# A change to a kernel

A Trainium2 kernel in Tile. Each change is traced through the code before it is run; then its result is given, and at the end why.

## The inputs

From the reference program:

~~~python
D_MODEL = 1024
BATCH = 1
SEQ = 1024
DEPTH = 1
N_META = 16
GRID_W = 64
HEAD_DIM = 64
BLOCK = 128
A_HEADS = 4
B_HEADS = 8
NA_ROWS_MAX = 8
NA_COLS = 16
C_HEADS = 8
C_KV_HEADS = 2
WINDOW = 128
T5_BUCKETS = 32
T5_MAX_DIST = 128
D_FF = 2816
N_BRANCH = 3
BRANCH_W = 512
A_COLS = 3 * A_HEADS * 2 * HEAD_DIM
B_COLS = 3 * B_HEADS * HEAD_DIM
C_COLS = (C_HEADS + 2 * C_KV_HEADS) * HEAD_DIM
IN_COLS = A_COLS + B_COLS + C_COLS
EPS = 1e-6
NEG = -1e30
kernel_name = "hybrid_gated_diff_natten_swa_encoder"
_drawn_inputs = setup_inputs
def setup_inputs(seed: int = 0) -> dict:
    key = jax.random.key(seed)
    ks = jax.random.split(key, 24)
    f32 = jnp.float32
    D = D_MODEL
    def nrm(k, shape, scale):
        return jax.random.normal(k, shape, f32) * scale
    def gain(k, shape):
        return 1.0 + 0.05 * jax.random.normal(k, shape, f32)
    return {
        "x": nrm(ks[0], (BATCH, SEQ, D), 1.0),
        "meta_tokens": nrm(ks[1], (N_META, D), 1.0),
        "t5_table": nrm(ks[2], (T5_BUCKETS, A_HEADS + C_HEADS), 0.5),
        "norm_ffn1": gain(ks[3], (DEPTH, D)),
        "w_ffn1_in": nrm(ks[4], (DEPTH, D, 2 * D_FF), D ** -0.5),
        "w_ffn1_out": nrm(ks[5], (DEPTH, D_FF, D), D_FF ** -0.5),
        "norm_mix": gain(ks[6], (DEPTH, D)),
        "w_in": nrm(ks[7], (DEPTH, D, IN_COLS), D ** -0.5),
        "lambda_q1": nrm(ks[8], (DEPTH, HEAD_DIM), 0.1),
        "lambda_k1": nrm(ks[9], (DEPTH, HEAD_DIM), 0.1),
        "lambda_q2": nrm(ks[10], (DEPTH, HEAD_DIM), 0.1),
        "lambda_k2": nrm(ks[11], (DEPTH, HEAD_DIM), 0.1),
        "subln_gain": gain(ks[12], (DEPTH, 2 * HEAD_DIM)),
        "natten_rpb": nrm(ks[13], (DEPTH, B_HEADS, 2 * NA_ROWS_MAX - 1, 2 * NA_COLS - 1), 0.5),
        "sink_logits": nrm(ks[14], (DEPTH, C_HEADS), 0.5),
        "w_branch": nrm(ks[15], (DEPTH, N_BRANCH, BRANCH_W, D), BRANCH_W ** -0.5),
        "w_gate": nrm(ks[16], (DEPTH, N_BRANCH, D, D), D ** -0.5),
        "w_out": nrm(ks[17], (DEPTH, D, D), D ** -0.5),
        "norm_ffn2": gain(ks[18], (DEPTH, D)),
        "w_ffn2_in": nrm(ks[19], (DEPTH, D, 2 * D_FF), D ** -0.5),
        "w_ffn2_out": nrm(ks[20], (DEPTH, D_FF, D), D_FF ** -0.5),
        "final_norm": gain(ks[21], (D,)),
    }
def setup_inputs(seed=0):
    import zlib
    import numpy as np
    out = dict(_drawn_inputs(seed))
    spreads = {}
    factors = {'lambda_k1': 8.0,
     'lambda_q2': 8.0,
     'subln_gain': 3.041,
     'sink_logits': 72.43,
     'norm_ffn2': 3.164}
    for name, (base, spread) in spreads.items():
        noise = np.random.default_rng([zlib.crc32(name.encode()), seed]).standard_normal(out[name].shape)
        drawn = base * np.exp(spread * noise) if base else spread * noise
        out[name] = __import__('jax').numpy.asarray(drawn.astype(out[name].dtype))
    for name, factor in factors.items():
        out[name] = (out[name] * factor).astype(out[name].dtype)
    return out
~~~

## The kernel

This version passes the check below. Parts that the changes do not touch are left out, as marked.

~~~python
import math
from contextlib import ExitStack
import concourse.bass as bass
import concourse.tile as tile
from concourse import mybir
from concourse.masks import make_identity
from concourse._compat import with_exitstack
F32 = mybir.dt.float32
F32R = mybir.dt.float32r
AF = mybir.ActivationFunctionType
ALU = mybir.AluOpType
P = 128
D = 1024
S = 1024
NM = 16
NT = S + NM
KT = D // P
DFF = 2816
NHT = DFF // P
EPS = 1e-6
BIG = 1e30
REL_A = 2064
REL_C = 512
REL_M = 160
NVEC = REL_A + REL_C + REL_M
WB = 128
W1 = NT // 4
W2 = S // 4
SLOT = (0, 1, 3, 4, 5, 6, 2)
class Trunk:
    def __init__(self, ctx, tc, a):
        self.ctx, self.tc, self.nc, self.a = ctx, tc, tc.nc, a
        self.rr = 0
    def setup(self):
        nc, tc, ctx, a = self.nc, self.tc, self.ctx, self.a
        self.cp = ctx.enter_context(tc.tile_pool(name="cp", bufs=1))
        self.pp = ctx.enter_context(tc.tile_pool(name="pp", bufs=1, space=bass.MemoryType.PSUM))
        self.dr = ctx.enter_context(tc.tile_pool(name="dr", bufs=1, space=bass.MemoryType.DRAM))
        cp = self.cp
        self.ident = cp.tile([P, P], F32, name="ident")
        make_identity(nc, self.ident)
        self.ones = cp.tile([P, P], F32, name="ones")
        nc.vector.memset(self.ones, 1.0)
        self.o1024 = cp.tile([P, 2], F32, name="o1024")
# ... lines 45 to 52 stand in the diff
        nc.vector.memset(self.zero16, 0.0)
        self.onec = cp.tile([P, NM], F32, name="onec")
        nc.vector.memset(self.onec, 1.0)
        self.R = cp.tile([P, NT], F32, name="R")
        self.gT = cp.tile([P, 25], F32, name="gT")
        self.g08 = cp.tile([P, 1], F32, name="g08")
        self.lamc = cp.tile([P, 2], F32, name="lamc")
        self.nsink = cp.tile([P, 8], F32, name="nsink")
        self.t15 = cp.tile([P, 8], F32, name="t15")
        self.h1d = self.dr.tile([KT, P, S], F32, name="h1d")
        self.h2t = self.dr.tile([8, P, D], F32, name="h2t")
        self.opd = self.dr.tile([3, 2, 7, P, 4 * W1], F32, name="opd")
        self.actd = self.dr.tile([NHT, P, S], F32, name="actd")
        self.optd = self.dr.tile([3, 2, 7, P, 1024], F32, name="optd")
        self.yd = self.dr.tile([12, P, S], F32, name="yd")
        self.gd = self.dr.tile([3 * KT, P, S], F32, name="gd")
        self.vecd = self.dr.tile([12, NVEC], F32, name="vecd")
        self.repA = self.dr.tile([P, 4 * REL_A], F32, name="repA")
        self.repC = self.dr.tile([P, 8 * (REL_C + REL_M)], F32, name="repC")
        self.rpbd = self.dr.tile([120, WB], F32, name="rpbd")
        self.repB = self.dr.tile([64, 120 * WB], F32, name="repB")
    BANKS = {"d": 1, "s": 3, "t": 3, "o": 1}
    DT = "stdstost"
    def ps(self, tag):
        return self.pp.tile([P, 512], F32, tag="ps_" + tag, name="ps_" + tag, bufs=self.BANKS[tag])
    def psd(self):
        tag = self.DT[self.rr % len(self.DT)]
        self.rr += 1
        return self.ps(tag)
    def copy_r(self, out, in_, scale=1.0):
        self.nc.scalar.activation(out, in_, AF.Copy, scale=scale)
# ... lines 84 to 88 left out
    def wcols(self, w, col, sub=None, raw=None):
        nc, wp = self.nc, self.wp
        if raw is None:
            raw = wp.tile([P, D], F32, tag="wr", name="wr", bufs=1)
# ... lines 93 to 96 left out
        H, L = (self.up.tile([P, 512], F32R, tag=tag, name=tag, bufs=4) for tag in ("wH", "wL"))
# ... lines 98 to 101 left out
    def dense(self, ps, W, XH, XL, c0, n, nk=KT):
        mm = self.nc.tensor.matmul
        order = self.KORD if nk == KT else range(nk)
        for i, k in enumerate(order):
            H, L = W[k // 4]
            ks = slice(k % 4 * P, (k % 4 + 1) * P)
            mm(ps[:, :n], H[:, ks], XH[k][:, c0:c0 + n], start=(i == 0), stop=False)
            mm(ps[:, :n], H[:, ks], XL[k][:, c0:c0 + n], start=False, stop=False)
            mm(ps[:, :n], L[:, ks], XH[k][:, c0:c0 + n], start=False, stop=(i == nk - 1))
    pre = {}
    def ahead(self, W, col, chunks, tags):
        for (c0, n), tag in zip(chunks, tags):
            self.pre[col, c0] = ps = self.ps(tag)
            self.dense(ps, W, self.uh, self.ul, c0, n)
    def proj(self, box, col, c0, n):
        ps = self.pre.pop((col, c0), None)
        if ps is None:
            ps = self.dps()
            self.dense(ps, box["W"], self.uh, self.ul, c0, n)
        return ps
    def wfirst(self, col):
        W = self.W0.pop(col, None)
        return self.wcols(self.w_in, col, self.sub_pool) if W is None else W
    def new_u(self):
        self.uh = [self.up.tile([P, NT], F32R, tag=f"uh{k}", name=f"uh{k}") for k in range(KT)]
        self.ul = [self.up.tile([P, NT], F32R, tag=f"ul{k}", name=f"ul{k}") for k in range(KT)]
    def split_u(self, k, h, gcol, c0, n):
        g = self.gT[:, gcol + k:gcol + k + 1]
        self.nc.scalar.activation(self.uh[k][:, c0:c0 + n], h, AF.Copy, scale=g)
# ... lines 131 to 137 stand in the diff
            grp = [blocks[i]]
            while i + len(grp) < len(blocks) and len(grp) < 3 and blocks[i + len(grp)][2] == P and grp[0][2] == P:
                grp.append(blocks[i + len(grp)])
            n = grp[0][2]
            w = n * len(grp)
# ... lines 143 to 160 stand in the diff
        while i < len(blocks):
            b, n = blocks[i][0], blocks[i][2]
            k = 1
            while i + k < len(blocks) and blocks[i + k][2] == n:
                k += 1
            cs = slice(b, b + k)
# ... lines 167 to 175 stand in the diff
        for i, n in enumerate(("norm_ffn1", "norm_mix", "norm_ffn2")):
            nc.scalar.dma_start(out=cs[8 * i:8 * i + 8], in_=a[n][0].rearrange("(k p) -> k p", p=P))
        nc.scalar.dma_start(out=cs[24:25], in_=a["subln_gain"])
        pg = self.psd()
        nc.tensor.transpose(pg[:, :25], cs[:25, :], self.ident[:25, :25])
        nc.vector.tensor_copy(self.gT, pg[:, :25])
        nc.vector.tensor_scalar_mul(self.g08, pg[:, 24:25], 1.0 - 0.2)
    def load_x(self, pool, hT, blocks):
        nc, a = self.nc, self.a
        for b, c0, n in blocks:
            p1, th, tl = self.slot_tags(pool, 1, 6 if b == 8 else b % 7)
            xt = p1.tile([P, D], F32, tag=tl, name="xt")
            src = a["meta_tokens"] if b == 8 else a["x"][0, b * P:(b + 1) * P, :]
            nc.sync.dma_start(out=xt[:n], in_=src)
            for kq in range(2):
                ps = self.psd()
                for k in range(4):
                    nc.tensor.transpose(ps[:, k * n:(k + 1) * n], xt[:n, (4 * kq + k) * P:(4 * kq + k + 1) * P],
                                        self.ident[:n, :n])
                src = ps[:, :4 * n].rearrange("p (k c) -> p k c", c=n)
                dst = hT[:, 4 * kq:4 * kq + 4, c0:c0 + n]
                if kq or 4 <= b < 8:
                    nc.scalar.copy(dst, src)
                else:
                    nc.vector.tensor_copy(dst, src)
            sq = p1.tile([P, D], F32, tag=th, name="sq0")
            st = pool.tile([P, 2], F32, tag="st", name="st", bufs=4)
            nc.scalar.activation(sq[:n], xt[:n], AF.Square, accum_out=st[:n, 0:1])
            nc.vector.tensor_scalar(out=st[:n, 0:1], in0=st[:n, 0:1], scalar1=1.0 / D, scalar2=EPS,
                                    op0=ALU.mult, op1=ALU.add)
            nc.gpsimd.tensor_tensor(out=st[:n, 1:2], in0=st[:n, 0:1], in1=self.mhalf[:n, 0:1], op=ALU.pow)
            self.rstd_rows(st, [(1, c0, n)], pool)
    BW = 384
    def bias_steps(self, pool):
        nc, a = self.nc, self.a
        def lam():
            lt = pool.tile([P, 4, 64], F32, tag="lt", name="lt")
            for i, n in enumerate(("lambda_q1", "lambda_k1", "lambda_q2", "lambda_k2")):
                nc.gpsimd.dma_start(out=lt[:, i, :], in_=a[n].broadcast_to([P, 64]))
            ls = pool.tile([P, 2], F32, tag="st", name="ls", bufs=4)
            for i in range(2):
                nc.vector.tensor_tensor_reduce(out=lt[:, 2 * i, :], in0=lt[:, 2 * i, :], in1=lt[:, 2 * i + 1, :],
                                               scale=1.0, scalar=0.0, op0=ALU.mult, op1=ALU.add,
                                               accum_out=ls[:, i:i + 1])
            le = pool.tile([P, 2], F32, tag="st", name="le", bufs=4)
            nc.scalar.activation(le, ls, AF.Exp)
# ... lines 222 to 252 left out
        def rpb():
            rt = pool.tile([120, WB], F32, tag="lt", name="rt")
            nc.vector.memset(rt, 0.0)
            nc.gpsimd.dma_start(out=rt[:, 48:79], in_=a["natten_rpb"][0].rearrange("h r c -> (h r) c"))
            nc.vector.tensor_scalar_mul(rt, rt, -1.0)
            nc.gpsimd.dma_start(out=self.rpbd, in_=rt)
# ... lines 259 to 262 left out
    def skew(self, rep, rows, row_w, off, dims):
        src = rep[0:1, 0:1]
        return bass.AP(tensor=src.tensor, offset=src.offset + off, ap=[[row_w - 1, rows]] + [list(d) for d in dims])
    def slot_tags(self, pool, b, i):
        z = self.zmap(b, i)
        if z is None:
# ... lines 269 to 280 left out
    def build_b(self, pool, bt, w, blk, h, gcol, c0, tags):
# ... lines 282 to 289 left out
        for q, t in ((0, b11), (1, b12), (3, b22), (2, b21)):
            hs = slice((q % 2) * w, (q % 2) * w + w)
            rs = slice(c0 + hs.start, c0 + hs.stop)
            for kk in range(4):
                k = kk + 4 * (q // 2)
                nc.vector.scalar_tensor_tensor(
                    out=t[:, kk * w:(kk + 1) * w], in0=h[:, k, hs], scalar=self.gT[:, gcol + k:gcol + k + 1],
                    in1=self.R[:, rs], op0=ALU.mult, op1=ALU.mult)
# ... lines 298 to 301 left out
        t2, t3, t4 = b11, b12, b21
        tt(out=t1, in0=b12, in1=b11, op=ALU.subtract)
        tt(out=t2, in0=b22, in1=t1, op=ALU.subtract)
        tt(out=t3, in0=b22, in1=b12, op=ALU.subtract)
        tt(out=t4, in0=t2, in1=b21, op=ALU.subtract)
        for i, src in ((2, t2), (3, t3), (4, t1), (6, b22), (5, t4)):
# ... lines 308 to 320 left out
    def station(self, pool, srcs, nk=4):
        nc = self.nc
        n = nk * P
        ra = self.up.tile([P, D], F32, tag="wr", name="ra")
        rb = pool.tile([P, D], F32, tag="wr2", name="rb")
        a11, a12, a21, a22 = raw = [r[:, o:o + n] for r in (ra, rb) for o in (0, 512)]
        for t, src in zip(raw, srcs):
            nc.sync.dma_start(out=t.rearrange("p (k c) -> p k c", c=P), in_=src)
        s1 = pool.tile([P, 512], F32, tag="s1", name="s1")[:, :n]
        s2 = pool.tile([P, 512], F32, tag="s2", name="s2")[:, :n]
        tt = nc.gpsimd.tensor_tensor
        def mats(i):
            if i == 0:
                tt(out=s1, in0=a21, in1=a22, op=ALU.add)
                tt(out=s2, in0=s1, in1=a11, op=ALU.subtract)
                tt(out=a21, in0=a11, in1=a21, op=ALU.subtract)
            src = (a11, a12, s2, a21, s1, a22, s2)[i]
            W = self.wsplit(src)
            if i == 2:
                tt(out=s2, in0=a12, in1=s2, op=ALU.subtract)
            return W
        return mats
    def products(self, mats, bts, w, nk, evac, after=None):
        mm = self.nc.tensor.matmul
        for i in range(7):
            H, L = mats(i)
            for b, bt in bts:
# ... lines 348 to 350 left out
                ps = self.psd()[:, :w]
                for x, (ks, (bH, bL), cs) in enumerate(sl):
                    mm(ps, H[:, ks], bH[:, cs], start=(x == 0), stop=False)
                    mm(ps, H[:, ks], bL[:, cs], start=False, stop=False)
                for x, (ks, (bH, bL), cs) in enumerate(sl):
                    mm(ps, L[:, ks], bH[:, cs], start=False, stop=(x == nk - 1))
                evac(b, i, ps)
            if after is not None:
                after(i)
    def vadd(self, out, a, b, op=ALU.add):
        self.nc.vector.tensor_tensor(out=out, in0=a, in1=b, op=op)
    def ffn_in(self, pool, w_in, bt, w, second, emit, after):
        nc = self.nc
        units = [(0, (0,)), (1, (0,)), (0, (1,)), (1, (1,))] + [(j, (0, 1)) for j in range(2, NHT)]
        for x, (j, blks) in enumerate(units):
# ... lines 366 to 395 left out
    def ffn_out(self, bt, w, srcs, build, groups, scratch, cview, done):
        nks = (4, 4, 3)
        for c, nk in enumerate(nks):
# ... lines 399 to 435 left out
    def ffn1(self, hT):
# ... lines 437 to 439 left out
        with tc.tile_pool(name="f1", bufs=1, reuse_waits="tile") as pool:
# ... lines 441 to 443 left out
            self.load_x(pool, hT, [(8, 0, NM)] + [(b, NM + P * b, P) for b in range(4)])
            self.build_b(pool, bt, w, 0, hT[:, :, 0:2 * w], 0, 0, ("oA0", "oT0", "e0"))
            acts = {}
            nxt = [[None] * 7, [None] * 7]
            def second():
                self.load_x(pool, hT, [(b, NM + P * b, P) for b in range(4, 8)])
                self.build_b(pool, bt, w, 1, hT[:, :, 2 * w:4 * w], 0, 2 * w, ("oA1", "oT1", "e1"))
            side = self.bias_steps(pool)
            def emit(j, b, g, u):
# ... lines 453 to 458 left out
                nc.vector.scalar_tensor_tensor(out=o[:, q:q + 2, :].rearrange("p i w -> p (i w)"), in0=g, scalar=0.5,
                                               in1=u, op0=ALU.mult, op1=ALU.mult)
                if j % 2 == 0:
                    return
                t = pool.tile([P, 4, w], F32, tag=f"oT{b}", name="tsum")
                self.tsums([t[:, i, :] for i in range(4)], *(o[:, i, :] for i in range(4)))
                c, kk = j // 8, (j // 2) % 4
                dst = self.opd[c, b][:, :, kk * w:(kk + 1) * w].rearrange("s p w -> p s w")
                nc.sync.dma_start(out=dst[:, 0, :], in_=o[:, 0, :])
                nc.sync.dma_start(out=dst[:, 1:3, :], in_=o[:, 2:4, :])
                nc.sync.dma_start(out=dst[:, 3:7, :], in_=t)
            def build(c, b, i, nk):
                return self.load_b(pool, b, i, w, self.opd[c, b, SLOT[i], :, :nk * w], nk)
            def after(i):
                for b in range(2):
                    nxt[b][i] = build(0, b, i, 4)
            self.ffn_in(pool, a["w_ffn1_in"][0], bt, w, second, emit, after)
            def srcs(c, n, nk):
                rows = w1o[8 * c * P:(8 * c + 2 * nk) * P, :].rearrange("(k i p) d -> i p k d", i=2, p=P)
                return [rows[i, :, :, m * P:(m + 1) * P] for m in (n, n + 4) for i in range(2)]
            ssum = pool.tile([P, NT], F32, tag="oA1", name="ssum")
            def square(m):
                if m == 0:
                    nc.scalar.activation(ssum, hT[:, m, :], AF.Square)
                    return
                sq = pool.tile([P, NT], F32, tag=f"oT{m // 4}", name="sq")
                nc.scalar.activation(sq, hT[:, m, :], AF.Square)
                (nc.vector if m % 4 == 3 else nc.gpsimd).tensor_add(ssum, ssum, sq)
            def done(n, b, i):
                if i == 6 and b and n < 3:
                    for m in (n, n + 4):
# ... lines 490 to 495 stand in the diff
            wv, wk = [self.wcols(self.w_in, c) for c in (1024, 512)]
            self.W0 = {1024: wv, 512: wk}
# ... lines 498 to 514 stand in the diff
    QCH = [(NM, 512), (NM + 512, 512)]
    VCH = [(0, 272), (272, 256), (528, 256), (784, 256)]
    def q_steps(self, col, box):
        nc, mp = self.nc, self.mp
        def step(i, c0, n):
            def f():
                if i == 0:
                    box["W"] = self.wcols(self.w_in, col, self.sub_pool)
                    box["q"] = mp.tile([P, 2, S], F32R, tag="q", name="q", bufs=2)
                T = box["q"]
                ps = self.proj(box, col, c0, n)
                t = mp.tile([P, 512], F32, tag="t", name="t", bufs=2)
                nc.vector.scalar_tensor_tensor(out=t, in0=ps, scalar=-0.125, in1=self.R[:, c0:c0 + n],
                                               op0=ALU.mult, op1=ALU.mult)
                cs = slice(c0 - NM, c0 - NM + n)
                self.copy_r(T[0:64, 0, cs], t[0:64])
                self.copy_r(T[64:128, 1, cs], t[64:128])
                self.sub(T[64:128, 0, cs], t[0:64], T[0:64, 0, cs].bitcast(F32))
                self.sub(T[0:64, 1, cs], t[64:128], T[64:128, 1, cs].bitcast(F32))
            return f
        return [step(i, c0, n) for i, (c0, n) in enumerate(self.QCH)]
    def k_steps(self, col, box, kind):
        nc, mp = self.nc, self.mp
        width = 1136 if kind == "C" else NT
        def step(i, c0, n):
            def f():
                if i == 0:
                    box["W"] = self.wfirst(col)
# ... lines 543 to 550 left out
                nc.vector.tensor_mul(t[:, :n], ps[:, :n], self.R[:, c0:c0 + n])
                if kind == "A":
                    pieces = [(t[:, :n], lambda z: z[:, c0:c0 + n])]
                elif kind == "B":
                    if i == 0:
                        pieces = [(t[:, 0:16], lambda z: z[:, 512:528]), (t[:, 16:272], lambda z: z[:, 0:256])]
                    else:
                        d0 = c0 - NM if i == 1 else c0
                        pieces = [(t[:, :n], lambda z: z[:, d0:d0 + n])]
                else:
                    off = 16 if i == 0 else 0
                    pieces = []
                    for b in (2 * i, 2 * i + 1):
                        pieces.append((t[:, off:off + P], lambda z, b=b: z[:, 144 * b:144 * b + P]))
                        off += P
                    if i == 0:
                        pieces.append((t[:, None, 0:16].broadcast_to([P, 7, 16]),
# ... lines 568 to 582 left out
        return [step(i, c0, n) for i, (c0, n) in enumerate(self.VCH)]
    def v_steps(self, col, box, kind):
        nc, mp = self.nc, self.mp
# ... lines 586 to 600 left out
        def step(i, c0, n):
            def f():
                if i == 0:
                    box["W"] = self.wfirst(col)
                    box["v"] = mp.tile([P, 9, 2 * P], F32R, tag="v", name="v", bufs=2)
                    if kind == "B":
                        box["vs"] = mp.tile([P, 4, 2 * P], F32R, tag="vs", name="vs", bufs=2)
                        box["mv"] = mp.tile([P, NM], F32, tag="mv", name="mv", bufs=1)
# ... lines 609 to 612 left out
                if kind == "B" and i >= 2:
                    nc.vector.tensor_mul(t[:, :n], ps[:, :n], self.R[:, c0:c0 + n])
                    tv = t[:, 256:416].rearrange("p (b c) -> p b c", c=80)
                    nc.vector.tensor_copy(tv[:, :, 0:64], t[:, :256].rearrange("p (b c) -> p b c", c=P)[:, :, 0:64])
                    nc.vector.tensor_copy(tv[:, :, 64:80], box["mv"][:, None, :].broadcast_to([P, 2, NM]))
# ... lines 618 to 625 left out
                nc.vector.tensor_mul(t[:, :n], ps[:, :n], self.R[:, c0:c0 + n])
                if kind == "B" and i == 0:
                    nc.vector.tensor_copy(box["mv"], t[:, 0:NM])
# ... lines 629 to 632 left out
                if i == 0:
                    pm = self.ps("t")
                    nc.tensor.transpose(pm[:NM, 0:P], t[:, 0:NM], self.ident)
                    split(v, pm, slice(8, 9), slice(0, NM), 1)
            return f
        return [step(i, c0, n) for i, (c0, n) in enumerate(self.VCH)]
    def gate_steps(self, br, n, box):
        nc, mp = self.nc, self.mp
        def step(i, c0, w):
            def f():
# ... lines 643 to 647 left out
                nc.vector.tensor_mul(t, ps, self.R[:, c0:c0 + w])
                nc.sync.dma_start(out=self.gd[br * KT + n, :, c0 - NM:c0 - NM + w], in_=t)
            return f
        return [step(i, c0, w) for i, (c0, w) in enumerate(self.QCH)]
    def scores(self, ps, q, s, qs, kh, kl, ks, n, koff=0):
# ... lines 653 to 656 left out
    def ttr(self, out, ps, bias, init, acc):
        self.nc.vector.tensor_tensor_reduce(out=out, in0=ps, in1=bias, scale=1.0, scalar=init, op0=ALU.add,
                                            op1=ALU.min, accum_out=acc)
    def cells(self, lst, rows, n):
        nc, mp = self.nc, self.mp
        pt = self.ps("t")
        for i, src in enumerate(lst):
            nc.tensor.transpose(pt[:rows, i * P:(i + 1) * P], src, self.ident)
# ... lines 665 to 667 left out
        self.copy_r(pH[:rows, :w], pt[:rows, :w])
        self.sub(pL[:rows, :w], pt[:rows, :w], pH[:rows, :w].bitcast(F32))
# ... lines 670 to 676 left out
    def unit_a(self, h):
        nc, mp = self.nc, self.mp
# ... lines 679 to 690 left out
        def smax(g, qi):
            def f():
# ... lines 693 to 697 left out
                for s in range(2):
                    e = mp.tile([P, NT], F32, tag="s", name="s", bufs=5)
                    for ci, (c0, n) in enumerate(((0, 348), (348, 348), (696, 344))):
# ... lines 701 to 703 left out
                        m = 3 * s + ci
                        self.ttr(e[:, c0:c0 + n], ps[:, :n], st["tb"][:, o:o + n],
                                 3e38 if ci == 0 else mx[:, m - 1:m], mx[:, m:m + 1])
                    nc.scalar.activation(e, e, AF.Exp, bias=mx[:, 3 * s + 2:3 * s + 3], scale=-1.0,
                                         accum_out=z[:, s:s + 1])
                    E.append(e)
# ... lines 710 to 713 left out
                nc.vector.scalar_tensor_tensor(out=E[0], in0=E[0], scalar=c[:, 0:1], in1=E[1],
                                               op0=ALU.mult, op1=ALU.add)
                st[qi] = E[0]
            return f
        def av(g, b):
            def f():
                v = bv["v"]
                if b == -1:
                    st["o"] = self.ps("o")
                    lst = [st[qi][:, 0:NM] for qi in range(2)]
                    rows = NM
                else:
                    lst = [st[qi][:, NM + (b + t) * P:NM + (b + t + 1) * P] for t in range(2) for qi in range(2)]
                    rows = P
                pH, pL = self.cells(lst, rows, len(lst))
                o = st["o"]
                def acc():
                    for t in range(len(lst) // 2):
                        kt = 8 if b == -1 else b + t
                        cs = slice(256 * t, 256 * t + 256)
                        first, last = b == -1, b == 6 and t == 1
                        mm = nc.tensor.matmul
                        mm(o[:, :256], v[:rows, kt, 0:P], pH[:rows, cs], start=first, stop=False)
                        mm(o[:, :256], v[:rows, kt, 0:P], pL[:rows, cs], start=False, stop=False)
                        mm(o[:, :256], v[:rows, kt, P:2 * P], pH[:rows, cs], start=False, stop=last)
                self.defer(acc)
            return f
        def norm(g):
            def f():
                self.defer(None)
                o = st["o"]
                sq = mp.tile([P, 256], F32, tag="sq", name="sq", bufs=2)
                nc.scalar.activation(sq, o[:, :256], AF.Square)
# ... lines 747 to 760 stand in the diff
            return f
        for g in range(4):
            if g % 2 == 0:
                steps.append(table(4 if g == 0 else 0))
            steps += [smax(g, 0), smax(g, 1)]
            steps += [av(g, b) for b in (-1, 0, 2, 4, 6)]
            steps.append(norm(g))
        return proj, steps
    def unit_b(self, t):
        nc, mp = self.nc, self.mp
        bq, bk, bv = {}, {}, {}
        proj = (self.v_steps(2560 + t * P, bv, "B") + self.k_steps(2048 + t * P, bk, "B")
                + self.q_steps(1536 + t * P, bq))
        steps = []
        st = {}
        def pos(b):
            return P * b + (NM if b >= 4 else 0)
        def table(s):
            def f():
                h = 2 * t + s
                tb = mp.tile([P, 1600], F32, tag="tb", name="tb", bufs=2)
                f3 = tb[:, :1024].rearrange("p (r y) -> p r y", y=64)
                base = h * 15 * WB + 63
                nc.sync.dma_start(out=f3[0:64, 0:15, :], in_=self.skew(
                    self.repB, 64, 120 * WB, base, [[WB, 15], [1, 64]]))
                nc.sync.dma_start(out=f3[64:128, 1:16, :], in_=self.skew(
                    self.repB, 64, 120 * WB, base, [[WB, 15], [1, 64]]))
                nc.gpsimd.memset(f3[0:64, 15:16, :], BIG)
                nc.gpsimd.memset(f3[64:128, 0:1, :], BIG)
                nc.gpsimd.tensor_tensor(out=f3, in0=f3, in1=self.cmask[:, None, :].broadcast_to([P, 16, 64]),
                                        op=ALU.add)
# ... lines 792 to 796 left out
        def smax(s, rp):
            def f():
                q, kh, kl = bq["q"], bk["kh"], bk["kl"]
                tb = st["tb"]
                if 2 <= rp <= 5:
                    sb = rp - 2
                    p0, nl = pos(sb), 512 - P * sb
                    segs = [(0, nl, 0, tb[:, 1024:1024 + nl]), (nl, NM, 576, self.zero16),
                            (nl + NM, 576 - nl, nl, tb[:, 1024 + nl:1600])]
                    width, cut = 592, (256, 384, 256, 336)[sb]
                elif rp < 2:
                    L = 7 - 2 * rp
                    p0, width, cut = 0, 528, 264
                    segs = [(0, 512, 0, tb[:, L * 64:L * 64 + 512]), (512, NM, 512, self.zero16)]
                else:
                    L = 15 - 2 * rp
                    p0, width, cut = 512, 528, 264
                    segs = [(0, NM, 512, self.zero16), (NM, 512, 0, tb[:, L * 64:L * 64 + 512])]
# ... lines 815 to 818 left out
                for b0, b1 in ((0, cut), (cut, width)):
                    ps = self.ps("s")
                    self.scores(ps, q, s, slice(rp * P, (rp + 1) * P), kh[:, s, :], kl, p0 + b0, b1 - b0)
                    for so, sn, dst, bias in segs:
                        lo, hi = max(so, b0), min(so + sn, b1)
                        if lo >= hi:
                            continue
                        self.ttr(e[:, dst + lo - so:dst + hi - so], ps[:, lo - b0:hi - b0],
                                 bias[:, lo - so:hi - so], 3e38 if np_ == 0 else mx[:, np_ - 1:np_],
                                 mx[:, np_:np_ + 1])
                        np_ += 1
                nc.scalar.activation(e[:, :width], e[:, :width], AF.Exp, bias=mx[:, np_ - 1:np_], scale=-1.0,
# ... lines 831 to 835 left out
        def av(s, g, part):
            def f():
# ... lines 838 to 848 left out
                if g in (0, 3):
# ... lines 850 to 858 left out
                    else:
                        pH, pL = self.cells([e[:, 512:528] for e in (e0, e1)], NM, 2)
                        acc(v[:NM, 8, vc], pH[:NM, :256], pL[:NM, :256], None, full, False, True)
# ... lines 862 to 880 left out
        def fin(s, g):
            def f():
                o = st["o"]
                r, x = slice(64 * s, 64 * s + 64), slice(64 - 64 * s, 128 - 64 * s)
                tmp = mp.tile([P, 256], F32, tag="sq", name="tmp", bufs=2)
# ... lines 886 to 890 left out
        for s in range(2):
            steps.append(table(s))
            for g in range(4):
                steps += [smax(s, 2 * g), smax(s, 2 * g + 1)]
                steps += [av(s, g, part) for part in range(3)]
                steps.append(fin(s, g))
        return proj, steps
    def unit_c(self, t, shared):
        nc, mp = self.nc, self.mp
# ... lines 900 to 909 left out
        def table():
            tb0 = mp.tile([P, 1600], F32, tag="tb", name="tb", bufs=2)
            tb = tb0[:, :1376].rearrange("p (h c) -> p h c", c=688)
            for i in range(2):
                h = 2 * t + i
                b = h * w
                for d0, n, off in ((0, P, b + 128), (144, P, b + 256), (288, P, b + 384),
                                   (416, P, b + 256), (544, NM, b + REL_C + 144), (560, P, b + 384)):
                    nc.sync.dma_start(out=tb[:, i, d0:d0 + n], in_=self.skew(self.repC, P, 8 * w, off, [[1, n]]))
                nc.gpsimd.tensor_scalar_mul(tb[:, i, P:P + NM], self.onec, self.t15[:, h:h + 1])
                nc.gpsimd.memset(tb[:, i, 272:288], BIG)
            st["tb"] = tb
        def smax(j):
            def f():
# ... lines 924 to 930 left out
                for i in range(2):
# ... lines 932 to 935 left out
                    nc.scalar.activation(e[:, i, :n], e[:, i, :n], AF.Exp, bias=mx[:, i:i + 1], scale=-1.0,
# ... lines 937 to 939 left out
                nc.scalar.activation(mx[:, 4:6], mx[:, 2:4], AF.Exp)
# ... lines 941 to 946 left out
        def av(j):
            def f():
# ... lines 949 to 952 left out
                blocks = [(b, 144 * (b - max(j - 1, 0))) for b in range(max(j - 1, 0), min(j + 1, 7) + 1)]
                groups = [blocks[0:2], blocks[2:3]] if len(blocks) == 3 else [blocks]
                first = True
                for grp in groups:
                    pH, pL = self.cells([e[:, i, c:c + P] for _, c in grp for i in range(2)], P, 0)
                    for x, (b, _) in enumerate(grp):
                        cs = slice(256 * x, 256 * x + 256)
                        mm(o[:, :256], v[:, b, vc], pH[:, cs], start=first, stop=False)
                        mm(o[:, :256], v[:, b, vc], pL[:, cs], start=False, stop=False)
                        first = False
                pH, pL = self.cells([e[:, i, P:P + NM] for i in range(2)], NM, 0)
                mm(o[:, :256], v[:NM, 8, vc], pH[:NM, :256], start=False, stop=False)
                mm(o[:, :256], v[:NM, 8, vc], pL[:NM, :256], start=False, stop=True)
                tmp = mp.tile([P, 256], F32, tag="sq", name="tmp", bufs=2)
                nc.scalar.copy(tmp[0:64], o[64:128, :256])
                if j % 2 == 0:
                    st["y"] = mp.tile([P, 256], F32, tag="y", name="y", bufs=2)
                y = st["y"]
                ys = slice(P * (j % 2), P * (j % 2) + P)
                nc.vector.tensor_add(y[0:64, ys], o[0:64, 0:128], tmp[0:64, 0:128])
                nc.vector.tensor_add(y[64:128, ys], o[0:64, 128:256], tmp[0:64, 128:256])
                if j % 2:
                    nc.sync.dma_start(out=self.yd[8 + t, :, P * (j - 1):P * (j + 1)], in_=y)
            return f
        steps.append(table)
        for j in range(8):
            steps += [smax(j), av(j)]
        return proj, steps
    def mixer(self):
        nc, a, tc = self.nc, self.a, self.tc
        with tc.tile_pool(name="mp", bufs=1, reuse_waits="tile") as mp:
# ... lines 984 to 990 stand in the diff
            self.dps = self.psd
            for f in units[0][0]:
                f()
            self.dps = lambda: self.ps("d")
            gates = [self.gate_steps(i // KT, i % KT, {}) for i in range(3 * KT)]
            gi = 0
            for i, (_, steps) in enumerate(units):
                fill = list(units[i + 1][0]) if i + 1 < len(units) else []
                for _ in range(self.GATES[i]):
                    fill += gates[gi]
                    gi += 1
                if i + 1 == len(units):
                    fill += [self.branch1_load] + self.branch0_steps()
                done = 0
                for k, f in enumerate(steps):
                    f()
                    want = (k + 1) * len(fill) // len(steps)
                    while done < want:
                        fill[done]()
                        done += 1
            self.W1 = self.wbranch(1, 0)
            self.merge()
    def load_y(self, i, H, L):
        raw = L[:, :S].bitcast(F32)
        self.nc.sync.dma_start(out=raw, in_=self.yd[i])
        self.copy_r(H[:, :S], raw)
        self.sub(L[:, :S], raw, H[:, :S].bitcast(F32))
    def wbranch(self, br, n):
        nc = self.nc
        raw = self.wp.tile([P, 512], F32, tag="wr", name="wr", bufs=1)
# ... lines 1021 to 1023 left out
    def branch0_steps(self):
        up = self.up
        box = {}
        self.mg = []
        def step(n, ci):
            def f():
                if n == 0 and ci == 0:
# ... lines 1031 to 1034 left out
                if ci == 0:
                    box["W"] = self.wbranch(0, n)
                    if n < 7:
                        self.mg.append(up.tile([P, S], F32, tag=f"ul{n}", name=f"mg{n}"))
                    else:
                        self.mg.append(self.mp.tile([P, S], F32, tag="s", name=f"mg{n}", bufs=5))
                ps = self.ps("dt"[ci])
                self.dense(ps, box["W"], box["H"], box["L"], 512 * ci, 512, nk=4)
                self.nc.scalar.copy(self.mg[n][:, 512 * ci:512 * ci + 512], ps)
            return f
        return [step(n, ci) for n in range(KT) for ci in range(2)]
    def branch1_load(self):
        mp = self.mp
# ... lines 1048 to 1056 left out
        mp = self.mp
# ... lines 1058 to 1065 left out
    def merge(self):
        nc, tc, mp = self.nc, self.tc, self.mp
        mg = self.mg
        tc.keep_in_program_order(nc.scalar.preload_act_table_set("sigmoid_and_others"))
# ... lines 1070 to 1074 left out
        for br in (1, 2):
            yH, yL = self.y1 if br == 1 else self.branch2_load()
            for n in range(KT):
# ... lines 1078 to 1081 left out
                W = self.W1 if br == 1 and n == 0 else self.wbranch(br, n)
                for ci in range(2):
                    cs = slice(512 * ci, 512 * ci + 512)
                    pb = self.psd()
                    self.dense(pb, W, yH, yL, 512 * ci, 512, nk=4)
# ... lines 1087 to 1090 left out
        for n in range(KT):
            self.ul.append(self.up.tile([P, NT], F32R, tag=f"ul{(n + 7) % 8}", name=f"ul{n}"))
        cols = [(n, 0, S) for n in range(6)] + [(n, 512 * ci, 512) for ci in range(2) for n in range(6, KT)]
        for n, c0, w in cols:
            cs = slice(c0, c0 + w)
            self.copy_r(self.uh[n][:, cs], mg[n][:, cs])
            self.sub(self.ul[n][:, cs], mg[n][:, cs], self.uh[n][:, cs].bitcast(F32))
    def out_proj(self, pool, hp, hT):
        nc, a = self.nc, self.a
        mh, ml = self.uh, self.ul
        ssum = None
        for ci in range(2):
            cs = slice(512 * ci, 512 * ci + 512)
            prev, ssum = ssum, (hp if ci else pool).tile([P, 512], F32, tag="ssum" if ci else "bh06", name="ssum")
            for n in range(KT):
                W = self.wcols(a["w_out"][0], n * P, raw=pool.tile([P, D], F32, tag="wr2", name="rb") if n % 2 else None)
                res = pool.tile([P, 512], F32, tag=("oA1", "e1")[n % 2], name="res")
                nc.sync.dma_start(out=res, in_=self.h1d[n][:, cs])
                ps = self.psd()
                self.dense(ps, W, mh, ml, 512 * ci, 512)
                nc.vector.tensor_add(hT[:, n, cs], ps, res)
                if n == 0:
                    nc.scalar.activation(ssum, hT[:, n, cs], AF.Square)
                else:
                    sq = pool.tile([P, 512], F32, tag="oT1", name="sq")
                    nc.scalar.activation(sq, hT[:, n, cs], AF.Square)
                    nc.vector.tensor_add(ssum, ssum, sq)
                if ci and n == 0:
                    self.token_half(pool, hT, prev, 0)
# ... lines 1120 to 1126 stand in the diff
        pt = self.ps("t")
        for i in range(4):
            nc.tensor.transpose(pt[:, i * P:(i + 1) * P], hT[:, n, (4 * ci + i) * P:(4 * ci + i + 1) * P], self.ident)
        nc.scalar.copy(tt, pt.rearrange("p (i c) -> p i c", c=P))
        nc.scalar.dma_start(out=self.h2t[4 * ci:4 * ci + 4, :, n * P:(n + 1) * P].rearrange("i p c -> p i c"), in_=tt)
    def ffn2(self, hp):
        nc, a, tc = self.nc, self.a, self.tc
        w = W2
        w2o = a["w_ffn2_out"][0]
        with tc.tile_pool(name="f2", bufs=1, reuse_waits="tile") as pool:
            hT = hp.tile([P, KT, S], F32, tag="h", name="h2T")
            ssum = self.out_proj(pool, hp, hT)
            bt = [[None] * 7, [None] * 7]
            self.zmap = lambda b, i: i if b else 7 if i == 4 else None
            self.build_b(pool, bt, w, 0, hT[:, :, 0:512], 16, NM, ("oA0", "oT0", "e0"))
            nxt = [[None] * 7, [None] * 7]
            def second():
                self.token_half(pool, hT, ssum, 1)
                self.build_b(pool, bt, w, 1, hT[:, :, 512:1024], 16, NM + 512, ("oA1", "oT1", "e1"))
            acts, wos = {}, {}
            side = [(n, ci) for ci in range(2) for n in range(KT)]
            def emit(j, b, g, u):
                if j > 2 and b == 0 and side:
                    self.token_major(pool, hT, *side.pop(0), "oA1")
                o = acts[b] = pool.tile([P, 512], F32, tag="oA0", name="act")
                nc.vector.scalar_tensor_tensor(out=o, in0=g, scalar=0.5, in1=u, op0=ALU.mult, op1=ALU.mult)
                nc.sync.dma_start(out=self.actd[j, :, 512 * b:512 * b + 512], in_=o)
                jj = 2 * (j // 2)
                if j % 2 == 0:
                    wos[b] = pool.tile([P, 4, w], F32, tag=("oT0", "oT1")[b], name="wo")
# ... lines 1157 to 1175 left out
            hacc = hp.tile([P, 8, D], F32, tag="h", name="hacc")
            for i in range(8):
                nc.sync.dma_start(out=hacc[:, i, :], in_=self.h2t[i])
            fn = pool.tile([P, D], F32, tag="oA0", name="fn")
            nc.gpsimd.dma_start(out=fn, in_=a["final_norm"].rearrange("(o d) -> o d", o=1).broadcast_to([P, D]))
            def srcs(c, n, nk):
                rows = self.actd[8 * c:8 * c + 2 * nk].rearrange("(k i) p t -> i p k t", i=2)
                return [rows[i, :, :, m * P:(m + 1) * P] for m in (n, n + 4) for i in range(2)]
            fst = {}
            def done(n, b, i):
# ... lines 1186 to 1189 left out
                first = i in (1, 4)
                if first:
                    fst[m] = pool.tile([P, 4], F32, tag="fst", name="fst", bufs=4)
                st = fst[m]
                sq = pool.tile([P, 512], F32, tag="oT1", name="fsq")
                nc.scalar.activation(sq, hacc[:, m, 512 * q:512 * q + 512], AF.Square, accum_out=st[:, q:q + 1])
                if first:
                    return
                nc.vector.tensor_add(st[:, 2:3], st[:, 0:1], st[:, 1:2])
                nc.vector.tensor_scalar(out=st[:, 2:3], in0=st[:, 2:3], scalar1=1.0 / D, scalar2=EPS,
                                        op0=ALU.mult, op1=ALU.add)
                nc.gpsimd.tensor_tensor(out=st[:, 3:4], in0=st[:, 2:3], in1=self.mhalf[:, 0:1], op=ALU.pow)
                for hh in range(2):
                    cs = slice(512 * hh, 512 * hh + 512)
                    h = hacc[:, m, cs]
                    nc.vector.scalar_tensor_tensor(out=h, in0=h, scalar=st[:, 3:4], in1=fn[:, cs],
                                                   op0=ALU.mult, op1=ALU.mult)
                    nc.sync.dma_start(out=a["out"][0, m * P:(m + 1) * P, cs], in_=h)
            self.pool = pool
            self.ffn_out(nxt, 512, srcs, build, lambda bt: [(0, bt)],
                         lambda b: [pool.tile([P, 512], F32, tag=t, name="ev") for t in ("e0", "e1", "oT0")],
                         lambda n, r, b, q: hacc[:, n + 4 * r, 512 * q:512 * q + 512], done)
    def run(self):
# ... lines 1213 to 1215 left out
        self.up = self.wp = self.ctx.enter_context(tc.tile_pool(name="up", bufs=1, reuse_waits="tile"))
        with tc.tile_pool(name="h1", bufs=1, side="right", reuse_waits="tile") as hp:
            self.ffn1(hp.tile([P, KT, NT], F32, tag="h", name="hT"))
        self.mixer()
        hp = self.ctx.enter_context(tc.tile_pool(name="h2", bufs=1, side="right", reuse_waits="tile"))
# ... lines 1221 to 1250 left out
def kernel(**inputs):
# ... lines 1252 to 1265 left out
    for i, (shape, dtype) in enumerate(_OUTS):
# ... lines 1267 to 1272 left out
~~~

## The check

Each version is built for the chip and then run in the instruction-level simulator with its race detector on. The run must end, and the outputs must be finite and agree with the reference within bounds. A version can fail by a data race, a semaphore race, a deadlock, NaN or inf, wrong values, a read of memory that it has not written, or a refusal by the build. The simulator fills memory that was never written with NaN and refuses most reads of bytes that still belong to an earlier tile. Tile gives a tile its slot at its first write; tiles of one tag take their slots in the order in which the code first writes them, while other ready work may be reordered; a deadlock over slots is found when the kernel is built.

## Change 1, to the kernel above

~~~diff
--- before.py
+++ after.py
@@ -45,8 +45,10 @@
         nc.vector.memset(self.o1024, 1.0 / D)
         self.epsc = cp.tile([P, 1], F32, name="epsc")
         nc.vector.memset(self.epsc, EPS)
-        self.epsp = cp.tile([P, 1], F32, name="epsp")
-        nc.vector.memset(self.epsp, EPS * P)
+        self.epsp = {}
+        for n in (P, D):
+            self.epsp[n] = cp.tile([P, 1], F32, name="epsp")
+            nc.vector.memset(self.epsp[n], EPS * n)
         self.mhalf = cp.tile([P, 16], F32, name="mhalf")
         nc.vector.memset(self.mhalf, -0.5)
         self.zero16 = cp.tile([P, NM], F32, name="zero16")
@@ -131,7 +133,7 @@
         self.nc.vector.scalar_tensor_tensor(
             out=self.ul[k][:, c0:c0 + n], in0=h, scalar=g, in1=self.uh[k][:, c0:c0 + n].bitcast(F32),
             op0=ALU.mult, op1=ALU.subtract)
-    def rstd_rows(self, r, blocks, pool, tag=None):
+    def rstd_rows(self, r, blocks, pool):
         nc = self.nc
         i = 0
         while i < len(blocks):
@@ -143,18 +145,17 @@
             dg = pool.tile([P, w], F32, tag="dg" if w <= P else "lt", name="dg", bufs=2 if w <= P else 1)
             for q, (b, c0, _) in enumerate(grp):
                 nc.vector.tensor_scalar_mul(dg[:n, q * n:(q + 1) * n], self.ident[:n, :n], r[:n, b:b + 1])
-            ps = self.ps(tag) if tag else self.psd()
+            ps = self.psd()
             nc.tensor.matmul(ps[:, :w], self.ones[:n, :], dg[:n, :w], start=True, stop=True)
             c0 = grp[0][1]
             nc.scalar.copy(self.R[:, c0:c0 + w], ps[:, :w])
             i += len(grp)
-    def stats_from_rows(self, rows, pool, blocks, base, tag=None, between=None):
+    def stats_from_rows(self, ssum, pool, blocks, base):
         nc = self.nc
-        ps = self.ps(tag) if tag else self.psd()
+        ps = self.psd()
         for b, c0, n in blocks:
-            for i, t in enumerate(rows):
-                nc.tensor.matmul(ps[:n, 2 * b:2 * b + 2], t[:, c0 - base:c0 - base + n], self.o1024,
-                                 start=(i == 0), stop=(i == len(rows) - 1))
+            nc.tensor.matmul(ps[:n, 2 * b:2 * b + 2], ssum[:, c0 - base:c0 - base + n], self.o1024,
+                             start=True, stop=True)
         v = pool.tile([P, 16], F32, tag="stv", name="stv")
         r = pool.tile([P, 16], F32, tag="str", name="str")
         i = 0
@@ -167,9 +168,15 @@
             nc.vector.tensor_scalar_add(v[:n, cs], ps[:n, 2 * b:2 * b + 2 * k:2], EPS)
             nc.gpsimd.tensor_tensor(out=r[:n, cs], in0=v[:n, cs], in1=self.mhalf[:n, 0:k], op=ALU.pow)
             i += k
-        if between is not None:
-            between()
-        self.rstd_rows(r, blocks, pool, tag)
+        self.rstd_rows(r, blocks, pool)
+    def rsqrt(self, r, t, ps, n):
+        nc = self.nc
+        nc.scalar.activation(r, ps, AF.Ln, bias=self.epsc, scale=1.0 / n)
+        nc.scalar.activation(r, r, AF.Exp, scale=-0.5)
+        nc.scalar.activation(t, r, AF.Square)
+        nc.vector.scalar_tensor_tensor(out=t, in0=ps, scalar=self.epsp[n], in1=t, op0=ALU.add, op1=ALU.mult)
+        nc.vector.tensor_scalar(out=t, in0=t, scalar1=-0.5 / n, scalar2=1.5, op0=ALU.mult, op1=ALU.add)
+        nc.vector.tensor_mul(r, r, t)
     def load_gains(self, pool):
         nc, a = self.nc, self.a
         cs = pool.tile([32, P], F32, tag="dg", name="cs", bufs=2)
@@ -490,6 +497,7 @@
                         nc.sync.dma_start(out=self.h1d[m], in_=hT[:, m, NM:NT])
                         square(m)
             self.pool = pool
+            tc.keep_in_program_order(nc.scalar.preload_act_table_set("natural_log_exp_and_others"))
             self.ffn_out(nxt, w, srcs, build, lambda bt: [(b, [bt[b]]) for b in range(2)],
                          lambda b: pool.tile([P, 3, w], F32, tag=f"e{b}", name="ev").rearrange("p q w -> q p w"),
                          lambda n, r, b, q: hT[:, n + 4 * r, (2 * b + q) * w:(2 * b + q + 1) * w], done)
@@ -498,17 +506,24 @@
             self.new_u()
             for k in self.KORD[:6]:
                 self.split_u(k, hT[:, k, :], 8, 0, NT)
-            last = []
-            for k, tag in ((3, "oT0"), (7, "oT1")):
+            chunks = [(0, 272), (272, 512), (784, 256)]
+            sums = [(self.ps("t"), c0, n) for c0, n in chunks]
+            def add_up(t, first, last):
+                for ps, c0, n in sums:
+                    nc.tensor.matmul(ps[:, :n], self.ones, t[:, c0:c0 + n], start=first, stop=last)
+            add_up(ssum, True, False)
+            for k, tag in ((7, "oT1"), (3, "oT0")):
                 for c0, n in ((0, 272), (272, NT - 272)):
                     self.split_u(k, hT[:, k, c0:c0 + n], 8, c0, n)
                     if c0 == 0:
                         sq = pool.tile([P, NT], F32, tag=tag, name="sq")
                         nc.scalar.activation(sq, hT[:, k, :], AF.Square)
-                        last.append(sq)
-            self.ahead(wv, 1024, self.VCH[:1], "sss")
-            self.stats_from_rows([ssum] + last, pool, [(b, NM + P * b, P) for b in range(8)] + [(8, 0, NM)], 0, "t",
-                                 lambda: self.ahead(wv, 1024, self.VCH[1:], "so" if 1 == 2 else "sso"))
+                if k == 3:
+                    self.ahead(wv, 1024, self.VCH[:1], "sss")
+                add_up(sq, False, k == 3)
+            for (ps, c0, n), tag in zip(sums, ("s1", "s2", "s1")):
+                self.rsqrt(self.R[:, c0:c0 + n], pool.tile([P, 512], F32, tag=tag, name="rt")[:, :n], ps[:, :n], D)
+            self.ahead(wv, 1024, self.VCH[1:], "ssso"[1:])
             self.ahead(wk, 512, self.VCH[:1], "d")
             for k in (3, 7):
                 nc.sync.dma_start(out=self.h1d[k], in_=hT[:, k, NM:NT])
@@ -747,14 +762,7 @@
                 pm = self.ps("t")
                 nc.tensor.matmul(pm[:, :256], self.ones, sq, start=True, stop=True)
                 r = mp.tile([P, 256], F32, tag="y", name="rs", bufs=2)
-                nc.scalar.activation(r, pm[:, :256], AF.Ln, bias=self.epsc, scale=1.0 / P)
-                nc.scalar.activation(r, r, AF.Exp, scale=-0.5)
-                t2 = mp.tile([P, 256], F32, tag="sq", name="t2", bufs=2)
-                nc.scalar.activation(t2, r, AF.Square)
-                nc.vector.scalar_tensor_tensor(out=t2, in0=pm[:, :256], scalar=self.epsp, in1=t2,
-                                               op0=ALU.add, op1=ALU.mult)
-                nc.vector.tensor_scalar(out=t2, in0=t2, scalar1=-0.5 / P, scalar2=1.5, op0=ALU.mult, op1=ALU.add)
-                nc.vector.tensor_mul(r, r, t2)
+                self.rsqrt(r, mp.tile([P, 256], F32, tag="sq", name="t2", bufs=2), pm[:, :256], P)
                 nc.vector.scalar_tensor_tensor(out=r, in0=o[:, :256], scalar=self.g08, in1=r,
                                                op0=ALU.mult, op1=ALU.mult)
                 nc.sync.dma_start(out=self.yd[h, :, 256 * g:256 * g + 256], in_=r)
@@ -984,7 +992,6 @@
             self.mp = mp
             self.cmask = mp.tile([P, 64], F32, tag="cm", name="cmask")
             nc.sync.dma_start(out=self.cmask, in_=a["colmask"])
-            tc.keep_in_program_order(nc.scalar.preload_act_table_set("natural_log_exp_and_others"))
             shared = ({}, {})
             units = [self.unit_a(h) for h in range(4)] + [self.unit_b(t) for t in range(4)] + \
                     [self.unit_c(t, shared) for t in range(4)]
@@ -1120,7 +1127,7 @@
         return ssum
     def token_half(self, pool, hT, ssum, ci):
         nc = self.nc
-        self.stats_from_rows([ssum], pool, [(b, NM + 512 * ci + P * b, P) for b in range(4)], NM + 512 * ci)
+        self.stats_from_rows(ssum, pool, [(b, NM + 512 * ci + P * b, P) for b in range(4)], NM + 512 * ci)
     def token_major(self, pool, hT, n, ci, tag):
         nc = self.nc
         tt = pool.tile([P, 4, P], F32, tag=tag, name="tt")
~~~

### Trace

1. Hunks in order.
- `setup`: `self.epsp` becomes a dict. The loop `for n in (P, D)` makes two [P,1] tiles in pool `cp` (bufs=1), both `name="epsp"`, with no tag, and memsets each.
- `rstd_rows` and `stats_from_rows`: the `tag`, `between` and multi-row arguments go. One row tile is summed per block.
- New `rsqrt(r, t, ps, n)`: three ScalarE and three VectorE instructions.
- `ffn1`: the Ln/Exp table preload moves ahead of `ffn_out`.
- `ffn1` tail: three `ps_t` banks hold cross-partition sums. `add_up` runs over `ssum` and two `sq` tiles, and `rsqrt` writes `self.R`.
- `norm`: calls `rsqrt(..., P)`.
- `mixer`: the preload is removed.
- `token_half`: passes `ssum` in place of a list.

2. Reduced `stats_from_rows`, used by `token_half`. Blocks 0..3 have c0 - base = 0, 128, 256, 384, all inside the [P,512] `ssum`. Each matmul writes columns 2b and 2b+1 with start and stop both true. Groups run one after another on disjoint columns, and none accumulates over a later start. The printed caller passes no tag, and the `ffn1` caller is gone. `load_x` calls `self.rstd_rows(st, [(1, c0, n)], pool)` with three arguments, which the new signature accepts. Nothing is left over.

3. `rsqrt` arithmetic for n = D. ps = sum of squares; r = exp(-0.5·ln(ps/D + EPS)); t = r². Then t = (ps + EPS·D)·r², and t·(-0.5/D) + 1.5 = 1.5 - 0.5·(ps/D + EPS)·r². r·t is a Newton step for the inverse square root. `epsp[D]` must hold EPS·1024, which matches `EPS * n`. For n = P it repeats the removed inline code. The in-place Exp and multiply are same-address elementwise operations, ordered by Tile. VectorE takes one PSUM tensor input (`ps`), and the other, t, is in SBUF. The Trainium skill's PSUM page allows one PSUM tensor input per VectorE instruction, so the operands are legal.

4. Sums. `chunks` = (0,272), (272,512), (784,256). The ends are 272, 784 and 1040 = NT, so all of R is covered. Each fits in 512 fp32, one bank. `BANKS["t"]` = 3, so the three `self.ps("t")` tiles occupy every t bank. `add_up(ssum, True, False)` starts each bank's group. Then k=7: `add_up(sq, False, False)`, and k=3: `add_up(sq, False, True)`. Each group holds its own bank, so no start clears another group's bits. Is another `ps("t")` or `psd()` asked for before `rsqrt` reads them? Between them stand `split_u`, Square and `ahead(wv, 1024, self.VCH[:1], "sss")`, where zip takes one tag, "s". None takes t. Question closed.

5. `ahead` tags. `"ssso"[1:]` is "sso", against VCH[1:], which has three chunks. In total s is used 3 times (3 banks), o once (1 bank) and d once (1 bank). All fit, and `proj` pops them by key. The dense products read only uh and ul, not R, so they do not need `rsqrt`.

6. Does the squared sum cover every k? The removed code summed `[ssum] + last` with last = squares of k 3 and 7. The new code adds the same three tiles. `done` skips those two in the same way (`n < 3`, m = n, n+4). The oT0 and oT1 tiles have each been read by `add_up` as well as written, and nothing later is seen to need them. The `rt` tiles use tags s1, s2, s1 at [P,512], the shape `station` gives those tags. The third waits for the first `rt`'s last read, which is `tensor_mul(r, r, t)` of chunk 0 and depends on nothing later.

7. Table preload. Printed ScalarE work after the new preload is Copy and Square until Ln and Exp. The ScalarE page says cheap functions sit in every set as filler and that `natural_log_exp_and_others` holds both Ln and Exp. The bodies of `ffn_out` are left out, so their activations are unseen. `norm` and the softmax steps use Ln, Exp and Square, and `cells` uses Copy. Nothing printed contradicts the placement.

8. Back to `epsp`. Which slot does each tile get? Pool `cp` has `bufs=1`, and neither call gives a tag. Here, without a tag, the tile's own name is the tag, and the loop's tiles share it. Every other printed untagged tile in `cp` has its own name, such as "ident", "ones", "o1024", "epsc", "mhalf", "zero16". Here both trips say `name="epsp"`. First trip n=128: tile E128 gets the only slot at `memset(self.epsp[128], EPS * 128)`. Second trip n=1024: tile E1024, same tag, one slot. Its memset is its first write, and it needs E128 released.

9. When is E128 released? Its release depends on all its accessors. Is E128 read after setup? `norm` calls `self.rsqrt(r, ..., pm[:, :256], P)`, which runs `scalar=self.epsp[n]` with n = 128. There are four such reads per head in unit_a, over four heads, all in the mixer. The dict keeps E128 referenced under key 128, so those reads name the old tile.

10. Can those reads finish before E1024's memset? `norm` reads `o`, built from v and E. v comes from `v_steps`, which does `tensor_mul(t[:, :n], ps[:, :n], self.R[:, c0:c0 + n])`. R for those columns comes from `self.rsqrt(self.R[:, c0:c0 + n], ..., D)`, whose scalar operand is `self.epsp[1024]`, written by the waiting memset. The cycle is: memset E1024 → release of E128 → norm's reads → v → R → rsqrt(D) → memset E1024. Reordering cannot break it, since each edge is a data or slot edge. Pools with more buffers would be fine, but `cp` has one.

11. Could the two tiles get separate slots after all? Only if the default tag were unique for each call. An inferred variable name would also be the same in both trips, because the source line is the same. The remaining doubt is the builder's handling of a subscripted target, but the explicit name is equal in both trips.

12. Weighing. The arithmetic, PSUM banks, chunk bounds and operands of the new path close. The one fault is the shared tag of the two `epsp` tiles in a one-slot pool, the first still to be read in `norm` when the second is first needed. It is a slot cycle on every schedule and would be met while the kernel is built, before any value is computed. The forecast is a deadlock over slots.

Verdict before the run: it deadlocks (chance of passing: 7 in 100).

### Result

The version deadlocked.

~~~text
DeadlockException: Deadlock detected!
Tile epsp_76 (needed by I-77, InstMemset from kernel.py::51) is waiting for a slot of tag 'epsp' (without tag= or offset=, a tile's tag is its name) of pool 'cp' (bufs=1); all of that tag's slots are held by epsp_74.
Tile rt_9335 (needed by I-9338, InstActivation from kernel.py::176) is waiting for a slot of tag 's1' of pool 'f1' (bufs=1); all of that tag's slots are held by rt_9321.
Tile ps_s_9492 (needed by I-9493, InstMatmult from kernel.py::110) is waiting for a slot of tag 'ps_s' (without tag= or offset=, a tile's tag is its name) of pool 'pp' (bufs=3); all of that tag's slots are held by ps_s_9293, ps_s_9342, ps_s_9367.
Tile ps_d_9554 (needed by I-9555, InstMatmult from kernel.py::110) is waiting for a slot of tag 'ps_d' (without tag= or offset=, a tile's tag is its name) of pool 'pp' (bufs=1); all of that tag's slots are held by ps_d_9417.
Tile wr_10022 (needed by I-10023, InstDMACopy from kernel.py::95) is waiting for a slot of tag 'wr' (without tag= or offset=, a tile's tag is its name) of pool 'up' (bufs=1); all of that tag's slots are held by wr_9728.
Tile wH_9730 (needed by I-9732, InstActivation from kernel.py::85) is waiting for a slot of tag 'wH' (without tag= or offset=, a tile's tag is its name) of pool 'up' (bufs=4); all of that tag's slots are held by wH_9236, wH_9240, wH_9589, wH_9593.
If the tiles on a line above must be live at the same time, raise bufs= for their tag or give some of them another tag.
  line 1276, in kernel: with _tile.TileContext(nc, schedule_with_timeline_sim=True) as tc:
~~~

## Trying a fix

Steps 8 to 10 found this fault: epsp_76, whose first write is the memset I-77, waits for the single slot of tag 'epsp' in pool 'cp' (bufs=1), held by epsp_74, the tile for n = 128. The s1, ps_s, ps_d, wr and wH lines likely queue behind it.

~~~diff
--- before.py
+++ after.py
@@ -48,5 +48,5 @@
         self.epsp = {}
         for n in (P, D):
-            self.epsp[n] = cp.tile([P, 1], F32, name="epsp")
+            self.epsp[n] = cp.tile([P, 1], F32, name=f"epsp{n}")
             nc.vector.memset(self.epsp[n], EPS * n)
         self.mhalf = cp.tile([P, 16], F32, name="mhalf")
~~~

The names epsp128 and epsp1024 give two tags, each with its own slot, so the second memset no longer waits for the reads in norm. The pool cp had one epsp slot before the change and now has two, a small growth in space. The remaining risk is a second fault in the new ffn1 tail: the third rt waits for the first, and the ps_s and ps_t banks are tightly held. The traced order closes there, so passing is likely. Chance of passing: 82 in 100.

The patched version was refused by the build.

~~~text
ValueError: Not enough space for pool "mp" with 117.25 kb per partition, max_allocated=0 in MemoryType.SB. There was 117.21875 kb per partition left
  Pool allocated at kernel.py:991
  line 1277, in kernel: trunk_kernel(tc, args)
~~~

### A second try, on top of the first

The run shows that the first cause was right: the deadlock over 'epsp' is gone. The message names a fault behind it: pool "mp" needs 117.25 kb per partition and 117.21875 kb is left, a gap of 0.03125 kb, which is 32 bytes. A [P, 1] F32 tile holds 4 bytes per partition, but SBUF slots are padded to 32 bytes, so the second tag in `cp`, which stays open through the mixer, costs exactly that gap. The change's loop over `(P, D)` asked for the second tile, and the first try's own tag gave it a slot. A repair can supply both constants from one slot. Two columns of one [P, 2] tile take 8 bytes and stay within the 32 that the old single tile took; shrinking a tile of `mp` would touch unrelated work.

~~~diff
--- before.py
+++ after.py
@@ -46,7 +46,7 @@
         self.epsc = cp.tile([P, 1], F32, name="epsc")
         nc.vector.memset(self.epsc, EPS)
-        self.epsp = {}
+        epsp = cp.tile([P, 2], F32, name="epsp")
+        self.epsp = {P: epsp[:, 0:1], D: epsp[:, 1:2]}
         for n in (P, D):
-            self.epsp[n] = cp.tile([P, 1], F32, name=f"epsp{n}")
             nc.vector.memset(self.epsp[n], EPS * n)
         self.mhalf = cp.tile([P, 16], F32, name="mhalf")
~~~

One padded slot of 32 bytes replaces two, so 117.25 kb should be left for "mp", exactly what it needs. Each memset writes its own column of one live tile, and no slot is awaited. A [P, 1] slice as the scalar operand has the same form as `st[:, 3:4]`. The fit has no slack, and the new ffn1 tail has not yet run to values; those are the remaining risks. Chance of passing: 88 in 100.

The patched version passed the check.

The run confirms that two columns of one tile remove the slot wait and fit beside `mp`; outputs agree with the reference. The second try is wrong to say that the first try's run shows the deadlock gone and a fault behind it: that run stopped inside `trunk_kernel` over the space for "mp", before the ordering at the end of the `TileContext` block, where the deadlock had been reported. Only this last run shows that the deadlock is gone. It does not show the version on a chip, where it was not run. The patch cures the fault for the check, adds no order and keeps the whole change. It gives up no room: `cp` holds one padded `epsp` slot, as before the change, and "mp" again takes all that is left. `epsc` could move in as a third column, which would free its own slot.

## Why change 1 failed

The deciding rule is that a tile without `tag=` or `offset=` takes its name as its tag, and that tag has as many slots as the pool's `bufs`, unless the `tile` call passes a `bufs=` of its own. The deadlock message states the tag part and gives bufs=1 for 'cp'. Before the change one `epsp` tile existed, so nothing competed for its slot.

The second rule is one of space: each SBUF slot is padded to a multiple of 32 bytes per partition, and a pool must fit in what the open pools leave. With one `epsp` slot in `cp` the mixer's pool just fits, so there was no room for another.

On a chip. The build stops while the instructions are being ordered, so no program exists and nothing reaches a chip.

The trace in hindsight. Steps 8 to 10 decided it: equal names, one slot, and reads of the first tile that depend on the second. The result settles step 11's doubt about separate slots. Step 9's four reads per head over four heads, sixteen calls, hold.

Step 5 is false in "read only uh and ul": `dense` also reads `H, L = W[k // 4]`. Its point stands, as R is not among the operands. Its counts recount correctly: three s, one o, one d.

Step 6 is false where it says that the first `rt`'s last read "depends on nothing later": that multiply needs t, which needs `self.epsp[1024]`, whose memset waits for `norm`'s reads in the mixer.

Step 7 rested partly on the left-out body of `ffn_out`.

Step 10 is false in "Pools with more buffers would be fine": a second slot ends the wait, but the first try's run shows that SBUF had no room for it. Step 12 weighed no space, so it did not see this limit on a repair.

To carry over. When a change turns one persistent tile into several made in a loop, check that each has its own name or tag, or that `bufs` covers them all, wherever an earlier one is still read after a later one is first written. Then count the padded slots against the space that later pools need; small constants can share one tile as columns.
